# A change to a kernel

A Trainium2 kernel in Tile for eight cores. Each change is traced through the code before it is run; then its result is given, and at the end why.

## The inputs

From the reference program:

~~~python
D_MODEL = 2048
BATCH = 1
SEQ = 256
DEPTH = 1
CHUNK = 64
N_META = 16
CONV_WIDTH = D_MODEL // 2
CONV_GROUPS = 8
CONV_KERNEL = 31
HEAD_DIM = 128
N_DELTA_HEADS = (D_MODEL // 2) // HEAD_DIM
DELTA_WIDTH = N_DELTA_HEADS * HEAD_DIM
SHORT_CONV = 4
MIX_WIDTH = CONV_WIDTH + DELTA_WIDTH
N_GROUPS = 4
EXPERTS_PER_GROUP = 8
N_EXPERTS = N_GROUPS * EXPERTS_PER_GROUP
TOP_K = 2
D_EXPERT = 512
EPS = 1e-6
IN_COLS = 2 * CONV_WIDTH + 4 * DELTA_WIDTH + 2 * N_DELTA_HEADS
kernel_name = 'hybrid_conformer_deltanet_hmoe'
_drawn_inputs = setup_float32
def setup_float32(seed: int = 0) -> dict:
    key = jax.random.key(0)
    ks = jax.random.split(key, 24)
    f32 = jnp.float32
    def nrm(k, shape, scale):
        return jax.random.normal(k, shape, f32) * scale
    dt = jnp.exp(jax.random.uniform(ks[9], (DEPTH, N_DELTA_HEADS), f32, math.log(1e-3), math.log(1e-1)))
    return {
        'x': nrm(ks[0], (BATCH, SEQ, D_MODEL), 1.0),
        'meta': nrm(ks[1], (N_META, D_MODEL), 1.0),
        'attn_norm': 1.0 + nrm(ks[2], (DEPTH, D_MODEL), 0.02),
        'w_in': nrm(ks[3], (DEPTH, D_MODEL, IN_COLS), D_MODEL ** -0.5),
        'conv_dw_w': nrm(ks[4], (DEPTH, CONV_KERNEL, CONV_WIDTH), CONV_KERNEL ** -0.5),
        'conv_dw_b': nrm(ks[5], (DEPTH, CONV_WIDTH), 0.02),
        'conv_ln_g': 1.0 + nrm(ks[6], (DEPTH, CONV_WIDTH), 0.02),
        'conv_ln_b': nrm(ks[7], (DEPTH, CONV_WIDTH), 0.02),
        'short_conv_w': nrm(ks[8], (DEPTH, SHORT_CONV, 3 * DELTA_WIDTH), SHORT_CONV ** -0.5),
        'a_log': jnp.log(jax.random.uniform(ks[10], (DEPTH, N_DELTA_HEADS), f32, 1.0, 16.0)),
        'dt_bias': dt + jnp.log(-jnp.expm1(-dt)),
        'delta_norm_g': 1.0 + nrm(ks[11], (DEPTH, HEAD_DIM), 0.02),
        'w_out': nrm(ks[12], (DEPTH, MIX_WIDTH, D_MODEL), MIX_WIDTH ** -0.5),
        'ffn_norm': 1.0 + nrm(ks[13], (DEPTH, D_MODEL), 0.02),
        'w_group': nrm(ks[14], (DEPTH, D_MODEL, N_GROUPS), D_MODEL ** -0.5),
        'b_group': nrm(ks[15], (DEPTH, N_GROUPS), 0.01),
        'w_router': nrm(ks[16], (DEPTH, D_MODEL, N_EXPERTS), D_MODEL ** -0.5),
        'b_router': nrm(ks[17], (DEPTH, N_EXPERTS), 0.01),
        'w_gate': nrm(ks[18], (DEPTH, N_EXPERTS, D_MODEL, D_EXPERT), D_MODEL ** -0.5),
        'w_up': nrm(ks[19], (DEPTH, N_EXPERTS, D_MODEL, D_EXPERT), D_MODEL ** -0.5),
        'w_down': nrm(ks[20], (DEPTH, N_EXPERTS, D_EXPERT, D_MODEL), D_EXPERT ** -0.5),
        'final_norm': 1.0 + nrm(ks[21], (D_MODEL,), 0.02),
    }
def setup_float32(seed=0):
    import zlib
    import numpy as np
    out = dict(_drawn_inputs(seed))
    spreads = {}
    factors = {'attn_norm': 3.403,
     'conv_ln_g': 12.531,
     'conv_ln_b': 24.536,
     'delta_norm_g': 3.714,
     'ffn_norm': 2.875,
     'b_group': 177.141,
     'b_router': 5.294,
     'final_norm': 21.144,
     'conv_dw_b': 3.368}
    for name, (base, spread) in spreads.items():
        noise = np.random.default_rng([zlib.crc32(name.encode()), seed]).standard_normal(out[name].shape)
        drawn = base * np.exp(spread * noise) if base else spread * noise
        out[name] = jnp.asarray(drawn.astype(out[name].dtype))
    for name, factor in factors.items():
        out[name] = (out[name] * factor).astype(out[name].dtype)
    return out
def setup_inputs():
    return {k: jnp.asarray(v).astype(jnp.bfloat16) for k, v in setup_float32(0).items()}
~~~

## The kernel

This version passes the check below. Parts that the changes do not touch are left out, as marked.

~~~python
import numpy as np
import ml_dtypes
from concourse import mybir
import concourse.bass as bass
F32 = mybir.dt.float32
F16 = mybir.dt.float16
BF16 = mybir.dt.bfloat16
I32 = mybir.dt.int32
U32 = mybir.dt.uint32
ACT = mybir.ActivationFunctionType
ALU = mybir.AluOpType
AX = mybir.AxisListType
ALL8 = [list(range(8))]
S8 = ("core_a", "core_b", "hbm")
EPS = 1e-6
C = 128
W = 96
NOSYNC = mybir.DependencyInfo(mybir.DependencyClass.NoSync, mybir.DependencyReason.DATA)
SYNC = mybir.DependencyInfo(mybir.DependencyClass.Sync, mybir.DependencyReason.DATA)
def input_shard_spec():
    return {
        "conv_dw_w": (None, None, S8),
        "conv_dw_b": (None, S8),
        "conv_ln_g": (None, S8),
        "conv_ln_b": (None, S8),
        "w_router": (None, S8, None),
        "w_group": (None, S8, None),
        "a_log": (None, S8),
        "dt_bias": (None, S8),
        "w_out": (None, None, S8),
    }
def kernel(tc, ins, outs):
# ... lines 33 to 35 left out
    pid_sp = nc.sync.partition_id()
    pid_act = nc.scalar.partition_id()
    pid_dve = nc.vector.partition_id()
    def bc(ap, shape):
        return ap.broadcast_to(shape)
    ptab = nc.inline_tensor((1.0 * np.arange(8)).astype(np.float32).reshape(8, 1), name="pidtab")
    cst = tc.alloc_tile_pool(name="cst", bufs=1)
    wpool = tc.alloc_tile_pool(name="wpool", bufs=7)
    late = tc.alloc_tile_pool(name="late", bufs=1)
    ptp = tc.alloc_tile_pool(name="ptp", bufs=2, space=bass.MemoryType.PSUM)
    pmm = tc.alloc_tile_pool(name="pmm", bufs=4, space=bass.MemoryType.PSUM)
    pbk = tc.alloc_tile_pool(name="pbk", bufs=2, space=bass.MemoryType.PSUM)
    mx = tc.alloc_tile_pool(name="mx", bufs=1)
    def ps(shape, dt=F32, name="mm"):
        return pmm.tile(shape, dt, tag="mm", name=name)
    def pst_(shape, dt=F32, name="tp"):
        return ptp.tile(shape, dt, tag="tp", name=name)
    def slot16(name):
        return wpool.tile([128, 8192], BF16, tag="ws", name=name)
# ... lines 55 to 67 left out
    R_AN, R_SC = 0, 16
    R_FN, R_CW, R_CB, R_LG, R_LB, R_NG, R_FS = 28, 44, 75, 76, 77, 78, 79
    NV = 81
    vecA = mx.tile([16, 128], BF16, name="vecA")
    vecS = mx.tile([12, 128], BF16, name="vecS")
    warm2 = mx.tile([128, 512], BF16, name="warm2")
    w2_ = v.memset(warm2[:], 0.0)
    vecB = mx.tile([53, 128], BF16, name="vecB")
# ... lines 76 to 82 left out
    wbd = mx.tile([128, 16, 16], BF16, name="wbd")
    with nc.allow_non_contiguous_dma(reason="gate columns"):
        sy.dma_start(out=wbd[:], in_=ins["w_in"][0, :, 6144:6160].rearrange("(j p) c -> p j c", p=128))
    adt = cst.tile([128, 2], BF16, name="adt")
    GA, GB, Q, K, V, Z = range(6)
    def load_seg(sg):
        sy.dma_start(out=win[sg],
                     in_=ins["w_in"][0, :, bass.ds(pid_sp * 128 + 1024 * sg, 128)].rearrange("(j p) c -> p j c", p=128))
# ... lines 91 to 104 left out
    pidf = cst.tile([128, 1], F32, name="pidf")
    sy.dma_start(out=pidf[:], in_=ptab[bass.ds(pid_sp, 1), 0].partition_broadcast(128))
    wo = late.tile([128, 16, 256], BF16, tag="b8a", name="wo")
# ... lines 108 to 110 left out
    xres = late.tile([128, 2, 256], BF16, name="xres")
    sy.dma_start(out=xres[:], in_=ins["x"][0, :, bass.ds(pid_sp * 256, 256)].rearrange("(b p) d -> p b d", p=128))
    wrb = late.tile([128, 2, 36], BF16, name="wrb")
    sy.dma_start(out=wrb[:, :, 0:4], in_=ins["w_group"][0].rearrange("(j p) c -> p j c", p=128))
    sy.dma_start(out=wrb[:, :, 4:36], in_=ins["w_router"][0].rearrange("(j p) c -> p j c", p=128))
    biasb = late.tile([128, 36], BF16, name="biasb")
# ... lines 117 to 119 left out
    def wload(out_, in_, after=None):
        d = sy.dma_start(out=out_, in_=in_)
        k = 3 if deep[0] else 2
        if len(chain) >= k:
            tc.add_manual_dep(d.ins, chain[-k], SYNC, reason="bounded prefetch")
        if chain:
            tc.add_manual_dep(d.ins, chain[-1], NOSYNC, reason="order")
        if after is not None:
            tc.add_manual_dep(d.ins, after, SYNC, reason="exchange first")
        chain.append(d.ins.name)
    def load_gu(name, e, after=[None] * 4):
        w = slot16(f"{name}{e}")[:].rearrange("p (j f) -> p j f", j=16)
        for h in range(4):
            wload(w[:, 4 * h:4 * h + 4, :],
                  ins[name][0, bass.ds(pid_sp + 8 * e, 1), 512 * h:512 * h + 512, :].rearrange("o (j p) f -> p (o j) f", p=128), after[h])
        return w
    def load_dn(n):
        w = slot16(f"wd{n}")[:].rearrange("p (e j f) -> p e j f", e=4, j=4)
        for e in range(4):
            wload(w[:, e], ins["w_down"][0, bass.ds(pid_sp + 8 * e, 1), :, 512 * n:512 * n + 512].rearrange("o (j p) f -> p (o j) f", p=128))
        return w
    WG, WU = [None] * 4, [None] * 4
# ... lines 142 to 145 left out
    def inorder(r):
        if last_pe[0] is not None:
            tc.add_manual_dep(r.ins, last_pe[0], NOSYNC, reason="PE order")
        last_pe[0] = r.ins.name
        return r
    def mm(out_, lhsT, rhs, start=True, stop=True):
        return inorder(pe.matmul(out_, lhsT=lhsT, rhs=rhs, start=start, stop=stop))
    def tr(out_, in_, ident):
        return inorder(pe.transpose(out_, in_, ident))
    def psb(shape, dt=F32, name="bk"):
        return pbk.tile(shape, dt, tag="bk", name=name)
    onef = cst.tile([128, 128], F32, name="onef")
    g.memset(onef[:], 1.0)
    idf = cst.tile([128, 128], F32, name="idf")
    idb = cst.tile([128, 128], BF16, name="idb")
    id16 = cst.tile([128, 128], F16, name="id16")
    for t_ in (idb, idf, id16):
        g.affine_select(out=t_[:], in_=onef[:], pattern=[[-1, 128]], compare_op=ALU.is_equal, fill=0.0, base=0, channel_multiplier=1)
    upf = cst.tile([128, 128], F32, name="upf")
    g.affine_select(out=upf[:], in_=onef[:], pattern=[[1, 128]], compare_op=ALU.is_ge, fill=0.0, base=0, channel_multiplier=-1)
    zf = mx.tile([128, 128], F32, tag="zt", bufs=1, name="zf")
    g.memset(zf[:], 0.0)
    neg = mx.tile([128, 128], F32, name="neg")
    g.affine_select(out=neg[:], in_=zf[:], pattern=[[1, 128]], compare_op=ALU.is_ge, fill=-1e30, base=0, channel_multiplier=-1)
    pos = mx.tile([128, 128], F32, name="pos")
    g.affine_select(out=pos[:], in_=zf[:], pattern=[[-1, 128]], compare_op=ALU.is_ge, fill=1e30, base=-1, channel_multiplier=1)
    bd = {b: mx.tile([128, 128], F16, name=f"bd{b}") for b in (16, 32, 64)}
    sel_tmp = mx.tile([128, 128], F32, tag="zt", bufs=1, name="sel_tmp")
# ... lines 174 to 179 left out
    bdsu = mx.tile([128, 128], F32, name="bdsu")
# ... lines 181 to 183 left out
    DM = {}
    for b, hi, lo in ((32, bd[32], bd[16]), (64, bd[64], bd[32])):
        DM[b] = mx.tile([128, 128], F16, name=f"dm{b}")
        g.tensor_tensor(out=DM[b][:], in0=lo[:], in1=hi[:], op=ALU.subtract)
    DM[128] = mx.tile([128, 128], F16, name="dm128")
    g.tensor_scalar(out=DM[128][:], in0=bd[64][:], scalar1=-1.0, scalar2=None, op0=ALU.add)
    nbd16 = mx.tile([128, 128], F16, name="nbd16")
    g.tensor_scalar(out=nbd16[:], in0=bd[16][:], scalar1=-1.0, scalar2=None, op0=ALU.mult)
    onem = cst.tile([128, 128], F32, name="onem")
    v.memset(onem[:], 1.0 / 128.0)
    oneb = cst.tile([128, 128], BF16, name="oneb")
    v.memset(oneb[:], 1.0)
    epst = cst.tile([128, 3], F32, name="epst")
    for k_, e_ in enumerate((EPS, EPS * EPS * 128.0, 4 * EPS)):
        v.memset(epst[:, k_:k_ + 1], e_)
    mhalf = cst.tile([128, 3], F32, name="mhalf")
    v.memset(mhalf[:], -0.5)
    def rsq(dst, src, scale, eps, shape, nm, after=None):
        x = cst.tile(shape, F32, name=nm + "x")
        i_ = v.tensor_scalar(out=x[:], in0=src, scalar1=scale, scalar2=eps, op0=ALU.mult, op1=ALU.add)
        if after is not None:
            tc.add_manual_dep(i_.ins, after.ins.name, NOSYNC, reason="order")
        return g.tensor_tensor(out=dst, in0=x[:], in1=mhalf[:, 0:shape[1]], op=ALU.pow)
    def rsq_wide(dst, p, eps):
        k = [EPS, EPS * EPS * 128.0, 4 * EPS].index(eps)
        return s.activation(out=dst, in_=p, func=ACT.Abs_reciprocal_sqrt, bias=epst[:, k:k + 1])
    for _ in range(12):
        wp = pst_([128, 512], name="wp")
        mm(wp[:], warm2[:, 0:128], warm2[:])
    NPE = 11
    T_PE = list(range(0, NPE))
    T_DV = list(range(NPE, 24))
    T_PO = list(range(24, 31))
    s.preload_act_table_set("natural_log_exp_and_others")
    ss = mx.tile([128, 3], F32, name="ss")
# ... lines 219 to 222 left out
    tc.add_manual_dep(r0_.ins, w2_.ins.name, NOSYNC, reason="order")
    r1_ = s.activation(out=junk[:, 1, :], in_=xt[:, 1, :], func=ACT.Square, accum_out=ss[:, 2:3])
    vc = cst.tile([128, NV], F32, name="vc")
# ... lines 226 to 228 left out
        wp = pst_([128, 512], name="wp")
# ... lines 230 to 238 left out
        for jj in range(nj):
# ... lines 240 to 245 left out
    for j in range(16):
        if j in (7, 9, 11, 13, 15):
            prev_ = r1_ if j == 7 else last_uh
            last_uh = s.activation(out=uh[:, j, :], in_=pts[j], func=ACT.Copy, scale=vc[:, j:j + 1])
            tc.add_manual_dep(last_uh.ins, prev_.ins.name, NOSYNC, reason="order")
        else:
            prev_ = last_uv
            last_uv = v.tensor_scalar(out=uh[:, j, :], in0=pts[j], scalar1=vc[:, j:j + 1], scalar2=None, op0=ALU.mult)
            tc.add_manual_dep(last_uv.ins, prev_.ins.name, NOSYNC, reason="order")
    pvS_ = s.activation(out=vc[:, 16:28], in_=pvS[:], func=ACT.Copy)
    tc.add_manual_dep(pvS_.ins, last_uh.ins.name, NOSYNC, reason="order")
    rc = mx.tile([128, 3], F32, name="rc")
    rc_ = rsq(rc[:], ss[:], 1.0 / 2048, EPS, [128, 3], "r1", last_uv)
    for k in (4, 5, 6, 7, 8, 9, 10, 11, 0, 1, 2, 3):
        d_ = g.tensor_scalar(out=dsc[:, k, :], in0=idb[:], scalar1=vc[:, R_SC + k:R_SC + k + 1], scalar2=None, op0=ALU.mult)
        tc.add_manual_dep(d_.ins, rc_.ins.name, NOSYNC, reason="order")
    dr = mx.tile([128, 272], F32, tag="w1", bufs=1, name="dr")
# ... lines 263 to 265 left out
    OFF = [0, 16, 144]
    for _ in range(3):
        wp = psb([128, 512], name="wp")
# ... lines 269 to 273 left out
    def inproj(sg, two, p):
        for j in range(16):
            yield lambda j=j: mm(p[:], win[sg][:, j, :], uh[:, j, :], start=(j == 0), stop=(j == 15 and not two))
    def inproj_lo(sg, p):
        for j in range(16):
            yield lambda j=j: mm(p[:], win[sg][:, j, :], ul[:, j, :], start=False, stop=(j == 15))
    def run(it):
        for f in it:
            f()
# ... lines 283 to 299 left out
    bg = mx.tile([128, 3, 16], F32, name="bg")
    v.tensor_tensor(out=bg[:], in0=pbd[:], in1=bc(rc[:].unsqueeze(2), [128, 3, 16]), op=ALU.mult)
    adf = mx.tile([128, 2], F32, name="adf")
    tc.add_manual_dep(v.tensor_copy(adf[:], adt[:]).ins, last_dr.ins.name, NOSYNC, reason="order")
    bdt = mx.tile([128, 2, 3], F32, name="bdt")
    v.tensor_copy(bdt[:, 1, :], bg[:, :, bass.ds(pid_dve + 8, 1)].rearrange("p b c -> p (b c)"))
    v.tensor_scalar(out=bdt[:, 0, :], in0=bg[:, :, bass.ds(pid_dve, 1)].rearrange("p b c -> p (b c)"), scalar1=-80.0, scalar2=None, op0=ALU.max)
    m16 = mx.tile([128, 1], F32, name="m16")
    g.tensor_copy(m16[:], bd[16][:, 0:1])
    nega = mx.tile([128, 1], F32, name="nega")
    tc.add_manual_dep(s.activation(out=nega[:], in_=adf[:, 0:1], func=ACT.Exp).ins, last_uh.ins.name, NOSYNC, reason="order")
    t1 = mx.tile([128, 3], F32, name="t1")
    s.activation(out=t1[:], in_=bdt[:, 1, :], func=ACT.Abs, bias=adf[:, 1:2])
    t2 = mx.tile([128, 3], F32, name="t2")
    s.activation(out=t2[:], in_=t1[:], func=ACT.Exp, scale=-1.0)
    beta = mx.tile([128, 3], F32, name="beta")
    s.activation(out=beta[:], in_=bdt[:, 0, :], func=ACT.Exp, scale=-1.0)
    t3 = mx.tile([128, 3], F32, name="t3")
    ln_ = s.activation(out=t3[:], in_=t2[:], func=ACT.Ln, bias=1.0)
    def preload(name, after):
        i_ = s.preload_act_table_set(name)
        tc.add_manual_dep(i_.ins, after.ins.name, NOSYNC, reason="order")
        return i_
    preload("exp_and_others", ln_)
    gl = mx.tile([128, 3], F32, name="gl")
# ... lines 325 to 331 left out
    def short_pp(p, qi):
        pp = mx.tile([128, 275], F16, name=f"pp{qi}")
        g.memset(pp[:, 0:3], 0.0)
        v.tensor_tensor(out=pp[:, 3:275], in0=p[:], in1=rB[:], op=ALU.mult)
        return pp
    def short_conv(c, pp, qi):
        for k in range(4):
            yield lambda k=k: mm(c[:], dsc[:, 4 * qi + k, :], pp[:, k:k + 272], start=(k == 0), stop=(k == 3))
    def short_silu(c, qi):
        if qi != 1:
            y = mx.tile([128, 272], F16, name=f"y{qi}")
            s.activation(out=y[:], in_=c[:], func=ACT.Silu)
            return y
        th = mx.tile([128, 272], F32, tag="th", bufs=2, name=f"th{qi}")
        s.activation(out=th[:], in_=c[:], func=ACT.Tanh, scale=0.5)
        y = mx.tile([128, 272], F16, name=f"y{qi}")
        v.scalar_tensor_tensor(out=y[:], in0=th[:], scalar=1.0, in1=c[:], op0=ALU.add, op1=ALU.mult)
        return y
    res = {}
    UL = [12, 13, 14, 15] + list(range(12))
    def ul_part(j0, j1):
        for j in UL[j0:j1]:
            u_ = v.scalar_tensor_tensor(out=ul[:, j, :], in0=pts[j], scalar=vc[:, j:j + 1], in1=uh[:, j, :], op0=ALU.mult, op1=ALU.subtract)
            tc.add_manual_dep(u_.ins, last_uv.ins.name, SYNC, reason="order")
    def bulk_gen():
# ... lines 357 to 361 left out
        bB = mx.tile([128, 272], F32, name="bB")
# ... lines 363 to 365 left out
        aB = mx.tile([128, 272], F32, tag="w1", bufs=1, name="aB")
# ... lines 367 to 370 left out
        yhi = mx.tile([128, 286], BF16, name="yhi")
        ylo = mx.tile([128, 286], BF16, name="ylo")
        s.activation(out=yhi[:], in_=y32[:], func=ACT.Copy)
        g.tensor_tensor(out=ylo[:], in0=y32[:], in1=yhi[:], op=ALU.subtract)
        cb2 = mx.tile([128, 1], F32, name="cb2")
        v.tensor_scalar(out=cb2[:], in0=vc[:, R_CB:R_CB + 1], scalar1=2.0, scalar2=None, op0=ALU.mult)
        accD = mx.tile([128, 256], F32, name="accD")
        accP = mx.tile([128, 256], F32, name="accP")
        for i, k in enumerate(T_PO):
# ... lines 380 to 382 left out
            else:
                tmpP = mx.tile([128, 256], F32, tag="tmpP", bufs=2, name=f"tmpP{k}")
# ... lines 385 to 403 left out
        cv = mx.tile([128, 256], F32, tag="g1", bufs=4, name="cv")
# ... lines 405 to 411 left out
        cvc = mx.tile([128, 256], F32, tag="g1", bufs=4, name="cvc")
        v.tensor_tensor(out=cvc[:], in0=cv[:], in1=pmu[:], op=ALU.subtract)
        cs = mx.tile([128, 256], F32, tag="g1", bufs=4, name="cs")
# ... lines 415 to 424 left out
        zr = mx.tile([128, 256], F32, name="zr")
        v.tensor_tensor(out=zr[:], in0=pZ_[:, 16:272], in1=rB[:, 16:272], op=ALU.mult)
        zg = mx.tile([128, 256], F32, name="zg")
        s.activation(out=zg[:], in_=zr[:], func=ACT.Silu)
        res.update(zg=zg, cvc=cvc, pvr=pvr)
    def dv_taps(a, b):
        for i in range(a, b):
            k = T_DV[i]
            w = vc[:, R_CW + k:R_CW + k + 1]
            if i == 0:
                v.tensor_scalar(out=res["accD"][:], in0=res["y32"][:, k:k + 256], scalar1=w, scalar2=res["cb2"][:], op0=ALU.mult, op1=ALU.add)
            else:
                v.scalar_tensor_tensor(out=res["accD"][:], in0=res["y32"][:, k:k + 256], scalar=w, in1=res["accD"][:], op0=ALU.mult, op1=ALU.add)
    bulk = bulk_gen()
    def fill(n):
        for _ in range(n):
            f = next(bulk, None)
            if f is None:
                return
            f()
    pgc = pst_([128, 3], name="pgc")
    mm(pgc[:], upf[:], gl[:])
    gc = mx.tile([128, 3], F32, name="gc")
# ... lines 448 to 457 left out
    sqk = mx.tile([128, 272], BF16, name="sqk")
# ... lines 459 to 469 left out
    df = mx.tile([128, 3, 128], F32, tag="ua", bufs=1, name="df")
    v.tensor_tensor(out=df[:], in0=pgb[:], in1=bc(gc[:].unsqueeze(2), [128, 3, 128]), op=ALU.subtract)
    decT = xD[:, 0:384].rearrange("p (b c) -> p b c", b=3)
    decS = mx.tile([128, 3, 128], F32, name="decS")
    v.tensor_tensor(out=decS[:], in0=df[:], in1=bc(pos[:].unsqueeze(1), [128, 3, 128]), op=ALU.max)
    exps = [s.activation(out=decS[:], in_=decS[:], func=ACT.Exp, scale=-1.0)]
    kss = mx.tile([128, 3], F32, name="kss")
    v.tensor_scalar(out=kss[:], in0=pss[:], scalar1=4 * EPS, scalar2=None, op0=ALU.add)
    kr = mx.tile([128, 3], F32, name="kr")
    g.tensor_tensor(out=kr[:], in0=kss[:], in1=mhalf[:], op=ALU.pow)
    br2 = mx.tile([128, 3], F32, name="br2")
# ... lines 481 to 488 left out
    egc = mx.tile([128, 3], F32, name="egc")
    exps.append(s.activation(out=egc[:], in_=gc[:], func=ACT.Exp))
    kdc = mx.tile([128, 3], F32, name="kdc")
    kdc_ = s.activation(out=kdc[:], in_=df[:, :, 127], func=ACT.Exp)
    ld_ = preload("silu_and_others", kdc_)
    for x_ in exps:
        tc.add_manual_dep(ld_.ins, x_.ins.name, NOSYNC, reason="order")
    bgc = mx.tile([128, 3], F32, name="bgc")
    g.tensor_tensor(out=bgc[:], in0=br2[:], in1=egc[:], op=ALU.mult)
    hbeta = mx.tile([128, 3], F32, name="hbeta")
    g.tensor_tensor(out=hbeta[:], in0=beta[:], in1=kr[:], op=ALU.mult)
    DSm = {}
    for b in (32, 64, 128):
        DSm[b] = mx.tile([128, 2, 128], F16, name=f"DSm{b}")
# ... lines 503 to 505 left out
    P = mx.tile([128, 3, 128], F16, tag="P", bufs=3, name="P0")
# ... lines 507 to 511 left out
    Qm = mx.tile([128, 3, 128], F16, tag="Q", bufs=3, name="Q0")
    v.tensor_copy(Qm[:], pQT[:])
    Gs = mx.tile([128, 2, 128], F16, name="Gs")
    for b in range(2):
        s.activation(out=Gs[:, b], in_=pG[:, 1 + b, :], func=ACT.Copy, scale=br2[:, 1 + b:2 + b])
    E = {}
    for b in (32, 64, 128):
        E[b] = mx.tile([128, 2, 128], F16, name=f"E{b}")
# ... lines 520 to 523 left out
    kbg = mx.tile([128, 3, 128], F16, name="kbg")
    kd = mx.tile([128, 2, 128], F16, name="kd")
# ... lines 526 to 532 left out
    X = mx.tile([128, 3, 128], F16, tag="X", bufs=2, name="X1")
    v.tensor_tensor(out=X[:], in0=P[:], in1=idB, op=ALU.add)
    Zt = mx.tile([128, 3, 128], F16, tag="Z", bufs=2, name="Z1")
    v.tensor_tensor(out=Zt[:], in0=Qm[:], in1=idB, op=ALU.add)
    def mmn(p, lhs, rhs, n):
        for b in range(n):
            mm(p[:, b, :], lhs[:, b, :], rhs[:, b, :])
    def acc2(name, base, lhs, rhs, n):
        p = ps([128, n, 128], name=name)
        for b in range(n):
            mm(p[:, b, :], id16[:], base[:, b, :], start=True, stop=False)
            mm(p[:, b, :], lhs[:, b, :], rhs[:, b, :], start=False, stop=True)
        return p
    def upd(name, base, lhs, rhs, n):
        p = ps([128, n, 128], name=name)
        for b in range(n):
            mm(p[:, b, :], id16[:], base[:, b, :], start=True, stop=False)
            mm(p[:, b, :], lhs[:, b, :], rhs[:, b, :], start=False, stop=True)
        return p
    def square(st, P, Qm):
        pP = ps([128, 3, 128], name=f"pP{st}")
        mmn(pP, Qm, P, 3)
        pQ = ps([128, 3, 128], name=f"pQ{st}")
        mmn(pQ, P, Qm, 3)
        P2 = mx.tile([128, 3, 128], F16, tag="P", bufs=3, name=f"P{st + 1}")
        s.activation(out=P2[:], in_=pP[:], func=ACT.Copy)
        Q2 = mx.tile([128, 3, 128], F16, tag="Q", bufs=3, name=f"Q{st + 1}")
        v.tensor_copy(Q2[:], pQ[:])
        return P2, Q2
    def update(st, X, Zt, P, Qm):
        pX = upd(f"pX{st}", X, Qm, X, 3)
        X2 = mx.tile([128, 3, 128], F16, tag="X", bufs=2, name=f"X{st + 2}")
        v.tensor_copy(X2[:], pX[:])
        pZ = upd(f"pZ{st}", Zt, P, Zt, 3)
        Z2 = mx.tile([128, 3, 128], F16, tag="Z", bufs=2, name=f"Z{st + 2}")
        s.activation(out=Z2[:], in_=pZ[:], func=ACT.Copy)
        return X2, Z2
# ... lines 570 to 572 left out
    X, Zt = update(0, X, Zt, Pa, Qa)
    fill(2)
    Pc, Qc = square(2, Pb, Qb)
    X, Zt = update(1, X, Zt, Pb, Qb)
    fill(2)
    X, Zt = update(2, X, Zt, Pc, Qc)
    fill(8)
    ZM = Zt
    vn = mx.tile([128, 3, 128], F16, name="vn")
    vb = mx.tile([128, 3, 128], F16, name="vb")
    S = [None] * 2
    def meta_state():
# ... lines 585 to 596 left out
        S[0] = mx.tile([128, 128], F16, name="S0")
        s.activation(out=S[0][:], in_=pS0[:], func=ACT.Copy)
    X = X[:, 1:3, :]
    Zt = Zt[:, 1:3, :]
    for i, b in enumerate((32, 64, 128)):
        pp_ = ps([128, 2, 128], name=f"pp{b}")
        mmn(pp_, E[b], Zt, 2)
        Pp = mx.tile([128, 2, 128], F16, tag="Pp", bufs=2, name=f"Pp{b}")
# ... lines 605 to 611 left out
        Zn = mx.tile([128, 2, 128], F16, tag="Zn", bufs=2, name=f"Zn{b}")
        v.tensor_copy(Zn[:], pz[:])
        if b != 128:
# ... lines 615 to 617 left out
            Xn = mx.tile([128, 2, 128], F16, tag="Xn", bufs=2, name=f"Xn{b}")
            s.activation(out=Xn[:], in_=px[:], func=ACT.Copy)
            X = Xn[:]
# ... lines 621 to 629 left out
    ZT = [ZM[:, 0, :], Zt[:, 0, :], Zt[:, 1, :]]
# ... lines 631 to 633 left out
    nwT = mx.tile([128, 2, 128], F16, name="nwT")
# ... lines 635 to 639 left out
    intraT = mx.tile([128, 2, 128], F16, name="intraT")
    v.tensor_tensor(out=intraT[:], in0=pqk[:], in1=decT[:, 1:3, :], op=ALU.mult)
    qdT = mx.tile([128, 2, 128], F16, name="qdT")
    g.tensor_tensor(out=qdT[:], in0=yq[:, 16:272].rearrange("p (b t) -> p b t", b=2), in1=egB[:, 1:3, :], op=ALU.mult)
    qsq = mx.tile([128, 256], BF16, name="qsq")
    s.activation(out=qsq[:], in_=yq[:, 16:272], func=ACT.Square, scale=float(np.sqrt(128.0 * EPS)))
    fill(3)
    for b in (1, 2):
# ... lines 648 to 652 left out
        if b == 1:
            pst1 = ps([128, 128], name="pS1")
            mm(pst1[:], kd[:, 1, :], vn[:, 1, :])
            S[1] = mx.tile([128, 128], F16, name="S1")
            v.scalar_tensor_tensor(out=S[1][:], in0=S[0][:], scalar=egB[:, 1, 127:128], in1=pst1[:], op0=ALU.mult, op1=ALU.add)
            fill(5)
    po = ps([128, 2, 128], name="po")
# ... lines 660 to 663 left out
    def conv_tail():
        cvc, pvr = res["cvc"], res["pvr"]
        cr = mx.tile([128, 256], F32, tag="g1", bufs=4, name="cr")
        rsq_wide(cr[:], pvr[:], 4 * EPS)
        v.tensor_tensor(out=cvc[:], in0=cvc[:], in1=cr[:], op=ALU.mult)
        m32 = mx.tile([128, 256], F32, tag="g1", bufs=4, name="m32")
        s.activation(out=m32[:], in_=cvc[:], func=ACT.Silu, scale=vc[:, R_LG:R_LG + 1], bias=vc[:, R_LB:R_LB + 1])
        v.tensor_copy(mixc[:, 0, :], m32[:])
        v.tensor_tensor(out=mixc[:, 1, :], in0=m32[:], in1=mixc[:, 0, :], op=ALU.subtract)
        return cc.remote_dma_broadcast_einops(ec[:], mixc[:], remote_sem=sem_c, repeat="R p c t -> S p R c t")
    mixd = late.tile([128, 256], F16, name="mixd")
    mixc = late.tile([128, 2, 256], BF16, name="mixc")
    ed = late.tile([128, 8, 256], F16, tag="b4", name="ed")
    ec = late.tile([128, 8, 2, 256], BF16, tag="b8b", name="ec")
    e2 = late.tile([128, 2, 8, 256], BF16, tag="e2", name="e2")
    el = late.tile([128, 8, 74], F32, name="el")
# ... lines 680 to 685 left out
    osq = mx.tile([128, 256], BF16, name="osq")
# ... lines 687 to 690 left out
    of = mx.tile([128, 256], F32, name="of")
    v.scalar_tensor_tensor(out=of[:], in0=pof, scalar=vc[:, R_NG:R_NG + 1], in1=zg[:], op0=ALU.mult, op1=ALU.mult)
    orr = mx.tile([128, 256], F32, name="orr")
# ... lines 694 to 696 left out
    for i_ in range(14):
        wp = pst_([128, 512], name="wp2")
# ... lines 699 to 704 left out
    pmm = tc.alloc_tile_pool(name="pm2", bufs=6, space=bass.MemoryType.PSUM)
    mo = tc.alloc_tile_pool(name="mo", bufs=1)
# ... lines 707 to 716 left out
    h2 = late.tile([128, 2, 256], F32, name="h2")
    for b in range(2):
        v.tensor_tensor(out=h2[:, b, :], in0=ph[b][:], in1=xres[:, b, :], op=ALU.add)
    wrf = late.tile([128, 2, 36], F32, name="wrf")
    for j in range(2):
        w_ = v.tensor_scalar(out=wrf[:, j, :], in0=wrb[:, j, :], scalar1=vc[:, R_FS + j:R_FS + j + 1], scalar2=None, op0=ALU.mult)
        tc.add_manual_dep(w_.ins, last_mix.ins.name, NOSYNC, reason="DVE order")
# ... lines 724 to 727 left out
    h2T = mo.tile([128, 2, 2, 128], F32, tag="jt", name="h2T")
    v.tensor_copy(h2T[:, 0], ph2[:, 0])
    s.activation(out=h2T[:, 1], in_=ph2[:, 1], func=ACT.Copy)
    lgp = late.tile([128, 2, 37], F32, name="lgp")
    jk = mo.tile([128, 2, 256], F32, name="jk")
# ... lines 733 to 740 left out
    h2b = late.tile([128, 2, 256], BF16, name="h2b")
# ... lines 742 to 748 left out
    lg = mo.tile([128, 2, 37], F32, name="lg")
    lg_ = v.tensor_reduce(out=lg[:].rearrange("p b c -> p (b c)"), in_=el[:].rearrange("p r c -> p c r"), axis=AX.X, op=ALU.add)
    after = lg_.ins.name
# ... lines 752 to 754 left out
    for i_ in range(5):
        wp = pst_([128, 512], name="wp3")
        w_ = mm(wp[:], oneb[:], xres[:])
        if i_ == 0:
            tc.add_manual_dep(w_.ins, lg_.ins.name, SYNC, reason="order")
    r2 = mo.tile([128, 2], F32, name="r2")
    preload("exp_and_others", s.activation(out=r2[:], in_=lg[:, :, 36], func=ACT.Abs_reciprocal_sqrt, scale=1.0 / 2048, bias=epst[:, 0:1]))
    lo = mo.tile([128, 2, 36], F32, name="lo")
    for b in range(2):
        v.scalar_tensor_tensor(out=lo[:, b, :], in0=lg[:, b, 0:36], scalar=r2[:, b:b + 1], in1=biasb[:], op0=ALU.mult, op1=ALU.add)
    gm = mo.tile([128, 2], F32, name="gm")
    v.tensor_reduce(out=gm[:], in_=lo[:, :, 0:4], axis=AX.X, op=ALU.max)
    pen = mo.tile([128, 2, 4], F32, name="pen")
    for b in range(2):
        pen_ = v.tensor_scalar(out=pen[:, b], in0=lo[:, b, 0:4], scalar1=gm[:, b:b + 1], scalar2=-1e30, op0=ALU.is_lt, op1=ALU.mult)
    gd = mo.tile([128, 2, 4], F32, name="gd")
    gd_ = v.tensor_tensor(out=gd[:], in0=lo[:, :, 0:4], in1=bc(gm[:].unsqueeze(2), [128, 2, 4]), op=ALU.subtract)
    ge = mo.tile([128, 2, 4], F32, name="ge")
    s.activation(out=ge[:], in_=gd[:], func=ACT.Exp)
    le = mo.tile([128, 2, 4, 8], F32, name="le")
    tc.add_manual_dep(gd_.ins, pen_.ins.name, NOSYNC, reason="order")
    v.tensor_tensor(out=le[:], in0=lo[:, :, 4:36].rearrange("p b (g e) -> p b g e", g=4), in1=bc(pen[:].unsqueeze(3), [128, 2, 4, 8]), op=ALU.add)
    top = mo.tile([128, 2, 8], F32, name="top")
    idx = mo.tile([128, 2, 8], U32, name="idx")
# ... lines 779 to 781 left out
    iot4 = mo.tile([128, 4], F32, name="iot4")
    g.iota(iot4[:], pattern=[[8, 4]], base=0, channel_multiplier=0, allow_small_or_imprecise_dtypes=True)
    g.tensor_scalar(out=iot4[:], in0=iot4[:], scalar1=pidf[:], scalar2=None, op0=ALU.add)
    iotC = mo.tile([128, C], F32, name="iotC")
    g.iota(iotC[:], pattern=[[1, C]], base=1, channel_multiplier=0, allow_small_or_imprecise_dtypes=True)
    upb = mo.tile([128, 128], BF16, name="upb")
    g.tensor_copy(upb[:], upf[:])
    oh = mo.tile([128, 2, 2, 4], F32, name="oh")
    v.tensor_tensor(out=oh[:], in0=bc(idx[:, :, 0:2].unsqueeze(3), [128, 2, 2, 4]),
                    in1=bc(iot4[:].unsqueeze(1).unsqueeze(1), [128, 2, 2, 4]), op=ALU.is_equal)
    mk = mo.tile([128, 2, 4], BF16, name="mk")
    v.tensor_tensor(out=mk[:], in0=oh[:, :, 0], in1=oh[:, :, 1], op=ALU.add)
    pr = ps([128, 2, 4], name="pr")
    pc = ps([128, 9], name="pc")
    thr = mo.tile([128, 9], BF16, name="thr")
    g.memset(thr[:, 0:4], 0.0)
    g.memset(thr[:, 4:5], -C / 128.0)
    g.memset(thr[:, 5:9], -W / 128.0)
    mm(pr[:], upb[:], mk[:], start=True, stop=False)
    mm(pr[:, 1, :], oneb[:], mk[:, 0, :], start=False, stop=False)
    for e in range(3):
        for b in range(2):
            mm(pr[:, :, e + 1:4], oneb[:], bc(mk[:, b, e:e + 1].unsqueeze(1), [128, 2, 3 - e]), start=False, stop=(e == 2 and b == 1))
    mm(pc[:], oneb[:], thr[:], start=True, stop=False)
    for b in range(2):
        mm(pc[:, 5:9], oneb[:], mk[:, b, :], start=False, stop=False)
    for e in range(4):
        for b in range(2):
            mm(pc[:, e + 1:5], oneb[:], bc(mk[:, b, e:e + 1], [128, 4 - e]), start=False, stop=(e == 3 and b == 1))
    slot4 = mo.tile([128, 2, 4], F32, name="slot4")
    v.tensor_tensor(out=slot4[:], in0=pr[:], in1=mk[:], op=ALU.mult)
    slot = mo.tile([128, 2], F32, name="slot")
    v.tensor_reduce(out=slot[:], in_=slot4[:], axis=AX.X, op=ALU.add)
    sel = mo.tile([128, 2, C], F16, name="sel")
    for b in range(2):
        se_ = v.tensor_scalar(out=sel[:, b], in0=iotC[:], scalar1=slot[:, b:b + 1], scalar2=r2[:, b:b + 1], op0=ALU.is_equal, op1=ALU.mult)
    over = mo.tile([1, 1], I32, name="over")
    ov_ = v.tensor_reduce(out=over[:], in_=pc[0:1, 4:9], axis=AX.X, op=ALU.max)
    tc.add_manual_dep(ov_.ins, se_.ins.name, NOSYNC, reason="order")
    ET = mybir.EngineType
    too_many = nc.values_load(over[0:1, 0:1], engines=[ET.DVE, ET.PE, ET.Activation, ET.SP],
                              skip_runtime_bounds_check_because="compared with 0 only")
    def token_weights(sfx, after=None):
        pg = mo.tile([128, 2], F32, name="pg" + sfx)
        i0 = v.tensor_reduce(out=pg[:], in_=ge[:], axis=AX.X, op=ALU.add)
        v.reciprocal(pg[:], pg[:])
        w12 = mo.tile([128, 2, 2], F32, name="w12" + sfx)
        dv = mo.tile([128, 2], F32, name="dv" + sfx)
        i1 = v.tensor_tensor(out=dv[:], in0=top[:, :, 1], in1=top[:, :, 0], op=ALU.subtract)
        if after is not None:
            for i_ in (i0, i1):
                tc.add_manual_dep(i_.ins, after.ins.name, NOSYNC, reason="order")
        ev = mo.tile([128, 2], F32, name="ev" + sfx)
        ev_ = s.activation(out=ev[:], in_=dv[:], func=ACT.Exp)
        v.tensor_scalar(out=dv[:], in0=ev[:], scalar1=1.0, scalar2=None, op0=ALU.add)
        v.reciprocal(dv[:], dv[:])
        v.tensor_tensor(out=w12[:, :, 0], in0=dv[:], in1=pg[:], op=ALU.mult)
        v.tensor_tensor(out=w12[:, :, 1], in0=w12[:, :, 0], in1=ev[:], op=ALU.mult)
        ow = mo.tile([128, 2, 2, 4], F32, name="ow" + sfx)
        v.tensor_tensor(out=ow[:].rearrange("p b k e -> p (b k) e"), in0=oh[:].rearrange("p b k e -> p (b k) e"),
                        in1=bc(w12[:].rearrange("p b k -> p (b k)").unsqueeze(2), [128, 4, 4]), op=ALU.mult)
        return ow, ev_
    e2f = e2[:].rearrange("p b r t -> p b (r t)")
    def overflow():
        ow, _ = token_weights("o")
        wov = mo.tile([128, 2, 4], F32, name="wov")
        v.tensor_tensor(out=wov[:], in0=ow[:, :, 0, :], in1=ow[:, :, 1, :], op=ALU.add)
        ov1 = mo.tile([128, 2, 4], F32, name="ov1")
        v.tensor_tensor(out=ov1[:], in0=slot4[:], in1=bc(pc[:, 0:4].unsqueeze(1), [128, 2, 4]), op=ALU.subtract)
        v.tensor_scalar(out=ov1[:], in0=ov1[:], scalar1=float(W), scalar2=None, op0=ALU.is_gt)
        ov2 = mo.tile([128, 2, 4], F32, name="ov2")
        v.tensor_scalar(out=ov2[:], in0=slot4[:], scalar1=float(C), scalar2=None, op0=ALU.is_gt)
        v.tensor_tensor(out=ov1[:], in0=ov1[:], in1=ov2[:], op=ALU.max)
        v.tensor_tensor(out=wov[:], in0=wov[:], in1=ov1[:], op=ALU.mult)
        dg = mo.tile([128, 2, 128], F16, name="dg")
        for b in range(2):
            v.tensor_scalar(out=dg[:, b], in0=id16[:], scalar1=r2[:, b:b + 1], scalar2=None, op0=ALU.mult)
        ug2 = late.tile([128, 16, 256], F16, tag="b8b", name="ug2")
        for j in range(16):
            pq = ps([128, 2, 128], name=f"pq{j}")
            for b in range(2):
                mm(pq[:, b], e2f[:, b, 128 * j:128 * j + 128], dg[:, b])
            s.activation(out=ug2[:, j, :].rearrange("p (b t) -> p b t", b=2), in_=pq[:], func=ACT.Copy, scale=vc[:, R_FN + j:R_FN + j + 1])
        hidO = mo.tile([128, 4, 4, 256], F16, tag="hidT", name="hidO")
        def stage(src, nm):
            w = mo.tile([128, 4, 512], BF16, tag="stg", bufs=2, name=nm)
            sy.dma_start(out=w[:], in_=src.rearrange("o (j p) f -> p (o j) f", p=128))
            return w
        for e in range(4):
            pgu = []
            for nm in ("w_gate", "w_up"):
                pp2 = [ps([128, 512], name=f"po{nm}{e}{b}") for b in range(2)]
                for h in range(4):
                    w = stage(ins[nm][0, bass.ds(pid_sp + 8 * e, 1), 512 * h:512 * h + 512, :], f"so{nm}{e}{h}")
                    for jj in range(4):
                        j = 4 * h + jj
                        for b in range(2):
                            mm(pp2[b][:], ug2[:, j, 128 * b:128 * b + 128], w[:, jj, :], start=(j == 0), stop=(j == 15))
                pgu.append(pp2)
            for b in range(2):
                to = mo.tile([128, 512], F32, tag="te", bufs=2, name=f"to{e}{b}")
                s.activation(out=to[:], in_=pgu[0][b][:], func=ACT.Silu)
                ho = mo.tile([128, 512], F16, tag="y", bufs=2, name=f"ho{e}{b}")
                v.scalar_tensor_tensor(out=ho[:], in0=pgu[1][b][:], scalar=wov[:, b, e:e + 1], in1=to[:], op0=ALU.mult, op1=ALU.mult)
                pt_ = ptp.tile([128, 4, 128], F16, tag="tp", name=f"pho{e}{b}")
                for f in range(4):
                    tr(pt_[:, f, :], ho[:, 128 * f:128 * f + 128], id16[:])
                v.tensor_copy(hidO[:, e, :, 128 * b:128 * b + 128], pt_[:])
        for n in range(4):
            pp2 = [ps([128, 512], name=f"pyo{n}{b}") for b in range(2)]
            for e in range(4):
                w = stage(ins["w_down"][0, bass.ds(pid_sp + 8 * e, 1), :, 512 * n:512 * n + 512], f"sd{n}{e}")
                for f in range(4):
                    for b in range(2):
                        mm(pp2[b][:], hidO[:, e, f, 128 * b:128 * b + 128], w[:, f, :], start=(e == 0 and f == 0), stop=(e == 3 and f == 3))
            for b in range(2):
                v.tensor_copy(fb[:, b, 512 * n:512 * n + 512], pp2[b][:])
    fb = late.tile([128, 2, 2048], F16, tag="b8a", name="fb")
    g.memset(fb[:].rearrange("p b c -> p (b c)"), 0.0)
    with tc.If(too_many > 0):
        overflow()
    ow, ev_ = token_weights("", se_)
    preload("silu_and_others", ev_)
    wt = mo.tile([128, 2, 4], F16, name="wt")
    v.tensor_tensor(out=wt[:], in0=ow[:, :, 0, :], in1=ow[:, :, 1, :], op=ALU.add)
    sel01 = mo.tile([128, 2, C], F16, name="sel01")
    for b in range(2):
        v.tensor_scalar(out=sel01[:, b], in0=iotC[:], scalar1=slot[:, b:b + 1], scalar2=None, op0=ALU.is_equal)
    PW = C + W
    ug = mo.tile([128, 16, PW], F16, name="ug")
    g.memset(ug[:, :, C:PW], 0.0)
    wB = mo.tile([128, 4, PW], F16, name="wB")
    g.memset(wB[:, :, C:PW], 0.0)
    hidT = mo.tile([128, 4, 4, PW], F16, tag="hidT", name="hidT")
    g.memset(hidT[:].rearrange("p e f c -> p (e f c)"), 0.0)
    for q in range(4):
        pgt = ps([128, 4, C], name=f"pgt{q}")
        for jj in range(4):
            j = 4 * q + jj
            for b in range(2):
                pe_last = pe.matmul(pgt[:, jj, :], lhsT=e2f[:, b, 128 * j:128 * j + 128], rhs=sel[:, b], start=(b == 0), stop=(b == 1))
        for jj in range(4):
            j = 4 * q + jj
            gcol = vc[:, R_FN + j:R_FN + j + 1]
            if j % 2:
                s.activation(out=ug[:, j, 0:C], in_=pgt[:, jj, :], func=ACT.Copy, scale=gcol)
            else:
                v.tensor_scalar(out=ug[:, j, 0:C], in0=pgt[:, jj, :], scalar1=gcol, scalar2=None, op0=ALU.mult)
    cnt = mo.tile([1, 3], I32, name="cnt")
    v.tensor_scalar(out=cnt[:], in0=pc[0:1, 1:4], scalar1=float(C), scalar2=None, op0=ALU.min)
    first = [0] + [nc.values_load(cnt[0:1, e:e + 1], engines=[ET.DVE], min_val=0, max_val=C,
                                  skip_runtime_bounds_check_because="a count of tokens, at most C after the min above") for e in range(3)]
    e2own = mo.tile([128, 4, 2, 64], BF16, name="e2own")
    v.tensor_copy(e2own[:].rearrange("p n b c -> p b n c"),
                  e2f.rearrange("p b (n c) -> p b n c", n=4)[:, :, :, bass.ds(pid_dve * 64, 64)])
    pwb = ps([128, 4, C], name="pwb")
    for e in range(4):
        for b in range(2):
            mm(pwb[:, e, :], bc(wt[:, b, e:e + 1], [128, 128]), sel01[:, b], start=(b == 0), stop=(b == 1))
    s.activation(out=wB[:, :, 0:C], in_=pwb[:], func=ACT.Copy)
    selT = mo.tile([128, 2, 128], F16, name="selT")
    pst = ptp.tile([128, 2, 128], F16, tag="tp", name="pst")
    for b in range(2):
        pe.transpose(pst[:, b, :], sel01[:, b], id16[:])
    s.activation(out=selT[:], in_=pst[:], func=ACT.Copy)
    rin = late.tile([128, 4, 8, 2, 64], BF16, tag="b8b", name="rin")
    fa = late.tile([128, 4, 8, 66], F32, tag="e2", name="fa")
    col2 = tc.collective(replica_groups=ALL8, shared_outs=[rin[:], fa[:]], sems=8, stream="out")
    c2 = col2.__enter__()
    WD = []
    for e in range(4):
        off = first[e]
        win_ = (lambda t: t[:, :, bass.ds(off, W)]) if e else (lambda t: t[:, :, 0:W])
        if e:
            uw = mo.tile([128, 16, W], F16, tag="uw", bufs=2, name=f"uw{e}")
            v.tensor_copy(uw[:], win_(ug))
        else:
            uw = win_(ug)
        pgu = [ps([128, 4, W], name=f"pg{q}{e}") for q in range(2)]
        for q, w in ((0, WG[e]), (1, WU[e])):
            for f in range(4):
# ... lines 963 to 966 left out
        te = mo.tile([128, 4, W], F32, tag="te", bufs=2, name=f"te{e}")
# ... lines 968 to 976 left out
    gown = mo.tile([128, 4, 64], BF16, name="gown")
    with nc.allow_non_contiguous_dma(reason="own columns"):
        for n in range(4):
            gl_ = sy.dma_start(out=gown[:, n, :], in_=ins["final_norm"][bass.ds(pid_sp * 64 + 512 * n, 64)].partition_broadcast(128))
            tc.add_manual_dep(gl_.ins, after, SYNC, reason="exchange first")
    fo = late.tile([128, 2, 4, 8, 64], BF16, tag="b8a", name="fo")
    sent = {}
    def rs_piece(n):
# ... lines 985 to 989 left out
        h3f = mo.tile([128, 66], F32, tag="h3", bufs=2, name=f"h3{n}")
# ... lines 991 to 997 left out
    jf = mo.tile([128, 2, 64], F32, name="jf")
    for n in range(4):
        wd = WD[n]
        py = ps([128, 512], name=f"py{n}")
# ... lines 1002 to 1004 left out
        y = mo.tile([128, 512], F16, tag="y", bufs=2, name=f"y{n}")
        s.activation(out=y[:], in_=py[:], func=ACT.Copy)
        acc = mo.tile([128, 2, 512], BF16, tag="acc", bufs=2, name=f"acc{n}")
# ... lines 1008 to 1026 left out
    fsum = mo.tile([128, 2], F32, name="fsum")
    v.tensor_reduce(out=fsum[:], in_=fa[:, :, :, 64:66].rearrange("p n r b -> p b n r"), axis=AX.XY, op=ALU.add)
    rf = mo.tile([128, 2], F32, name="rf")
# ... lines 1030 to 1044 left out
~~~

## The check

Each version is built for the chip and then run in the instruction-level simulator with its race detector on. The run must end, and the outputs must be finite and agree with the reference within bounds. A version can fail by a data race, a semaphore race, a deadlock, NaN or inf, wrong values, a read of memory that it has not written, or a refusal by the build. The simulator fills memory that was never written with NaN and refuses most reads of bytes that still belong to an earlier tile. Tile gives a tile its slot at its first write; tiles of one tag take their slots in the order in which the code first writes them, while other ready work may be reordered; a deadlock over slots is found when the kernel is built. The race detector takes semaphore waits and drains, with what follows from them, as order. Queue order serves between TensorE's matmuls and transposes, except in the row-tile case below; on another engine it does not order a compute instruction's write after an earlier compute instruction's read, whatever the distance. It also counts as data races, when nothing orders them, two engines on one PSUM bank and 32-partition quadrant, reads included; two matmuls from different row tiles of one tiling mode into one bank and quadrant; and two Pool instructions in which different Q7 cores both read or both write the same 16 partitions, the cores being counted from each operand's start partition. A wait on an engine's compute instruction covers its earlier compute instructions. Most reads of SBUF or PSUM bytes last written under another tensor's name are refused, padding included.

## Change 1, to the kernel above

~~~diff
--- before.py
+++ after.py
@@ -808,18 +808,27 @@
     for e in range(4):
         for b in range(2):
             mm(pc[:, e + 1:5], oneb[:], bc(mk[:, b, e:e + 1], [128, 4 - e]), start=False, stop=(e == 3 and b == 1))
-    slot4 = mo.tile([128, 2, 4], F32, name="slot4")
-    v.tensor_tensor(out=slot4[:], in0=pr[:], in1=mk[:], op=ALU.mult)
-    slot = mo.tile([128, 2], F32, name="slot")
-    v.tensor_reduce(out=slot[:], in_=slot4[:], axis=AX.X, op=ALU.add)
-    sel = mo.tile([128, 2, C], F16, name="sel")
-    for b in range(2):
-        se_ = v.tensor_scalar(out=sel[:, b], in0=iotC[:], scalar1=slot[:, b:b + 1], scalar2=r2[:, b:b + 1], op0=ALU.is_equal, op1=ALU.mult)
+    for i_ in range(5):
+        wp = pst_([128, 512], name="wp4")
+        mm(wp[:], oneb[:], xres[:])
     over = mo.tile([1, 1], I32, name="over")
     ov_ = v.tensor_reduce(out=over[:], in_=pc[0:1, 4:9], axis=AX.X, op=ALU.max)
-    tc.add_manual_dep(ov_.ins, se_.ins.name, NOSYNC, reason="order")
+    slot4 = mo.tile([128, 2, 4], F32, name="slot4")
+    s4_ = v.tensor_tensor(out=slot4[:], in0=pr[:], in1=mk[:], op=ALU.mult)
+    slot = mo.tile([128, 2], F32, name="slot")
+    sl_ = v.tensor_reduce(out=slot[:], in_=slot4[:], axis=AX.X, op=ALU.add)
+    tc.add_manual_dep(ov_.ins, s4_.ins.name, NOSYNC, reason="order")
+    tc.add_manual_dep(sl_.ins, ov_.ins.name, NOSYNC, reason="order")
+    sel = mo.tile([128, 2, C], F16, name="sel")
+    for b in range(2):
+        se_ = v.tensor_scalar(out=sel[:, b], in0=iotC[:], scalar1=slot[:, b:b + 1], scalar2=r2[:, b:b + 1], op0=ALU.is_equal, op1=ALU.mult)
+    cnt = mo.tile([1, 3], I32, name="cnt")
+    cn_ = v.tensor_scalar(out=cnt[:], in0=pc[0:1, 1:4], scalar1=float(C), scalar2=None, op0=ALU.min)
+    tc.add_manual_dep(cn_.ins, se_.ins.name, NOSYNC, reason="order")
+    basef = mo.tile([128, 4], F32, name="basef")
+    s.activation(out=basef[:], in_=pc[:, 0:4], func=ACT.Copy)
     ET = mybir.EngineType
-    too_many = nc.values_load(over[0:1, 0:1], engines=[ET.DVE, ET.PE, ET.Activation, ET.SP],
+    too_many = nc.values_load(over[0:1, 0:1], engines=[ET.DVE, ET.PE, ET.Activation, ET.SP, ET.Pool],
                               skip_runtime_bounds_check_because="compared with 0 only")
     def token_weights(sfx, after=None):
         pg = mo.tile([128, 2], F32, name="pg" + sfx)
@@ -847,7 +856,7 @@
         wov = mo.tile([128, 2, 4], F32, name="wov")
         v.tensor_tensor(out=wov[:], in0=ow[:, :, 0, :], in1=ow[:, :, 1, :], op=ALU.add)
         ov1 = mo.tile([128, 2, 4], F32, name="ov1")
-        v.tensor_tensor(out=ov1[:], in0=slot4[:], in1=bc(pc[:, 0:4].unsqueeze(1), [128, 2, 4]), op=ALU.subtract)
+        v.tensor_tensor(out=ov1[:], in0=slot4[:], in1=bc(basef[:].unsqueeze(1), [128, 2, 4]), op=ALU.subtract)
         v.tensor_scalar(out=ov1[:], in0=ov1[:], scalar1=float(W), scalar2=None, op0=ALU.is_gt)
         ov2 = mo.tile([128, 2, 4], F32, name="ov2")
         v.tensor_scalar(out=ov2[:], in0=slot4[:], scalar1=float(C), scalar2=None, op0=ALU.is_gt)
@@ -862,40 +871,40 @@
             for b in range(2):
                 mm(pq[:, b], e2f[:, b, 128 * j:128 * j + 128], dg[:, b])
             s.activation(out=ug2[:, j, :].rearrange("p (b t) -> p b t", b=2), in_=pq[:], func=ACT.Copy, scale=vc[:, R_FN + j:R_FN + j + 1])
-        hidO = mo.tile([128, 4, 4, 256], F16, tag="hidT", name="hidO")
         def stage(src, nm):
             w = mo.tile([128, 4, 512], BF16, tag="stg", bufs=2, name=nm)
             sy.dma_start(out=w[:], in_=src.rearrange("o (j p) f -> p (o j) f", p=128))
             return w
-        for e in range(4):
+        with tc.For_i(0, 4) as e:
             pgu = []
             for nm in ("w_gate", "w_up"):
-                pp2 = [ps([128, 512], name=f"po{nm}{e}{b}") for b in range(2)]
+                pp2 = [ps([128, 512], name=f"po{nm}{b}") for b in range(2)]
                 for h in range(4):
-                    w = stage(ins[nm][0, bass.ds(pid_sp + 8 * e, 1), 512 * h:512 * h + 512, :], f"so{nm}{e}{h}")
+                    w = stage(ins[nm][0, bass.ds(pid_sp + 8 * e, 1), 512 * h:512 * h + 512, :], f"so{nm}{h}")
                     for jj in range(4):
                         j = 4 * h + jj
                         for b in range(2):
-                            mm(pp2[b][:], ug2[:, j, 128 * b:128 * b + 128], w[:, jj, :], start=(j == 0), stop=(j == 15))
+                            pe.matmul(pp2[b][:], lhsT=ug2[:, j, 128 * b:128 * b + 128], rhs=w[:, jj, :], start=(j == 0), stop=(j == 15))
                 pgu.append(pp2)
+            hidO = mo.tile([128, 4, 256], F16, tag="hidT", name="hidO")
             for b in range(2):
-                to = mo.tile([128, 512], F32, tag="te", bufs=2, name=f"to{e}{b}")
+                to = mo.tile([128, 512], F32, tag="te", bufs=2, name=f"to{b}")
                 s.activation(out=to[:], in_=pgu[0][b][:], func=ACT.Silu)
-                ho = mo.tile([128, 512], F16, tag="y", bufs=2, name=f"ho{e}{b}")
-                v.scalar_tensor_tensor(out=ho[:], in0=pgu[1][b][:], scalar=wov[:, b, e:e + 1], in1=to[:], op0=ALU.mult, op1=ALU.mult)
-                pt_ = ptp.tile([128, 4, 128], F16, tag="tp", name=f"pho{e}{b}")
+                ho = mo.tile([128, 512], F16, tag="y", bufs=2, name=f"ho{b}")
+                v.tensor_tensor(out=to[:], in0=to[:], in1=pgu[1][b][:], op=ALU.mult)
+                v.tensor_tensor(out=ho[:], in0=to[:], in1=bc(wov[:, b, bass.ds(e, 1)], [128, 512]), op=ALU.mult)
+                pt_ = ptp.tile([128, 4, 128], F16, tag="tp", name=f"pho{b}")
                 for f in range(4):
-                    tr(pt_[:, f, :], ho[:, 128 * f:128 * f + 128], id16[:])
-                v.tensor_copy(hidO[:, e, :, 128 * b:128 * b + 128], pt_[:])
-        for n in range(4):
-            pp2 = [ps([128, 512], name=f"pyo{n}{b}") for b in range(2)]
-            for e in range(4):
-                w = stage(ins["w_down"][0, bass.ds(pid_sp + 8 * e, 1), :, 512 * n:512 * n + 512], f"sd{n}{e}")
-                for f in range(4):
-                    for b in range(2):
-                        mm(pp2[b][:], hidO[:, e, f, 128 * b:128 * b + 128], w[:, f, :], start=(e == 0 and f == 0), stop=(e == 3 and f == 3))
-            for b in range(2):
-                v.tensor_copy(fb[:, b, 512 * n:512 * n + 512], pp2[b][:])
+                    pe.transpose(pt_[:, f, :], ho[:, 128 * f:128 * f + 128], id16[:])
+                v.tensor_copy(hidO[:, :, 128 * b:128 * b + 128], pt_[:])
+            for n in range(4):
+                w = stage(ins["w_down"][0, bass.ds(pid_sp + 8 * e, 1), :, 512 * n:512 * n + 512], f"sd{n}")
+                for b in range(2):
+                    py = ps([128, 512], name=f"pyo{n}{b}")
+                    for f in range(4):
+                        pe.matmul(py[:], lhsT=hidO[:, f, 128 * b:128 * b + 128], rhs=w[:, f, :], start=(f == 0), stop=(f == 3))
+                    fbn = fb[:, b, 512 * n:512 * n + 512]
+                    v.tensor_tensor(out=fbn, in0=fbn, in1=py[:], op=ALU.add)
     fb = late.tile([128, 2, 2048], F16, tag="b8a", name="fb")
     g.memset(fb[:].rearrange("p b c -> p (b c)"), 0.0)
     with tc.If(too_many > 0):
@@ -927,8 +936,6 @@
                 s.activation(out=ug[:, j, 0:C], in_=pgt[:, jj, :], func=ACT.Copy, scale=gcol)
             else:
                 v.tensor_scalar(out=ug[:, j, 0:C], in0=pgt[:, jj, :], scalar1=gcol, scalar2=None, op0=ALU.mult)
-    cnt = mo.tile([1, 3], I32, name="cnt")
-    v.tensor_scalar(out=cnt[:], in0=pc[0:1, 1:4], scalar1=float(C), scalar2=None, op0=ALU.min)
     first = [0] + [nc.values_load(cnt[0:1, e:e + 1], engines=[ET.DVE], min_val=0, max_val=C,
                                   skip_runtime_bounds_check_because="a count of tokens, at most C after the min above") for e in range(3)]
     e2own = mo.tile([128, 4, 2, 64], BF16, name="e2own")
~~~

### Trace

1. The hunks in order.
 - Hunk 1a adds five warm matmuls into `wp4`, tag "tp" (2 banks), from `oneb` and `xres`.
 - Hunk 1b creates `ov_` ahead of `slot4` and replaces its edge on `se_` by the order `s4_`, `ov_`, `sl_`.
 - Hunk 1c moves `cnt` up, with an edge on `se_`.
 - Hunk 1d adds `basef` [128,4] F32, written by ScalarE from `pc[:, 0:4]`.
 - Hunk 1e adds `ET.Pool` to the load of `too_many`.
 - Hunk 2 makes `ov1` read `basef` in place of PSUM.
 - Hunk 3 rolls the expert loop into `tc.For_i(0, 4)`, shrinks `hidO` to [128,4,256], drops `mm`/`tr` ordering inside, and adds each expert's down product into `fb`.
 - Hunk 4 deletes the old place of `cnt`.

2. `wp4`: `mm(wp[:], oneb[:], xres[:])`. The moving operand is 2 x 256 = 512 bf16 columns and the output is 512 fp32, one 2 KiB bank. `xres` was loaded by DMA and `oneb` set by memset; both have earlier readers. Tag "tp" has two slots. Trips 0 and 1 take one each, and trip 2 needs trip 0's release. No reader holds a `wp`, so its release hangs only on its own matmul. The next "tp" users are `pt_` inside the branch and `pst` after it. No earlier "tp" tile waits on a later one. Closed.

3. DVE order. `tc.add_manual_dep(ov_.ins, s4_.ins.name, ...)` points from an instruction created earlier to one created later. Does that close a cycle? `s4_` needs `pr` and `mk`. `ov_` needs `pc` and `s4_`. `sl_` needs `slot4` and `ov_`. `se_` needs `slot`, `iotC`, `r2`. `cn_` needs `pc` and `se_`. Nothing that feeds `s4_` reads `over`, so the graph is acyclic: s4, ov, sl, se, se, cn. The edge is by name and is drawn at compile time, so creation order is not what decides it. `over`, `slot4` and `slot` carry separate default tags, so no slot order opposes the edge either. The dependence of `slot` on `slot4` is a true read-after-write that Tile gives its own wait, so the inserted `ov_` need not supply one.

4. `pc` now has readers on two engines: DVE in `ov_` (columns 4 to 8, partition 0) and `cn_` (columns 1 to 3), and ScalarE in `basef` (columns 0 to 3, all partitions). Can two reads meet in one bank and quadrant? The Trainium skill's PSUM page says that even two reads by different engines collide there. All three reads name one tensor, `pc`, and Tile serializes any same-bank pair of two engines within a tensor. Closed by that tracker. Writers: `mm(pc[:], oneb[:], thr[:], start=True, stop=False)` covers all nine columns, so column 0 holds 0 and columns 1 to 3 hold running counts before any read. `wp4` lies in another pool and so in other banks.

5. Values of `over`, `cnt` and `basef`. `over` is the same reduction over `pc[0:1, 4:9]`. `cnt` is the same `min` with C. Its registers are loaded after the branch by `first = [0] + [nc.values_load(cnt[0:1, e:e + 1], engines=[ET.DVE] ...`. `cnt` is a tile of its own, and nothing in the branch writes it. `basef` is an fp32 copy of the columns that `ov1` formerly read, and Copy is a filler function in every activation set. `bc(basef[:].unsqueeze(1), [128, 2, 4])` is [128,1,4] widened in the middle, matching `slot4`. `basef` is written outside the branch, before the read inside.

6. Rolled loop and engines. By default the back edge of a `For_i` joins all engines in barriers. If Pool skipped the branch test while the others looped, a barrier could wait for ever. `engines=[ET.DVE, ET.PE, ET.Activation, ET.SP, ET.Pool]` now gives Pool the condition too, so all five take the same path on one core. There is no exchange between cores inside `overflow`, so cores may differ in path. Closed by that line.

7. Loop indices. On e = 0, 1, 3 the SP index `pid_sp + 8 * e` gives, for core 7, experts 7, 15, 31; `N_EXPERTS` is 32. On DVE, `wov[:, b, bass.ds(e, 1)]` gives columns 0, 1, 3 of 4 as [128,1], widened to 512. These are the columns that `wov[:, b, e:e + 1]` took in the unrolled form. Inside the loop `pe.matmul` and `pe.transpose` carry no manual edges. `last_pe` stays at the last `pq` matmul, in the same branch, and the next user, `pwb`, comes later in code.

8. Slots in one trip. "mm" has six banks. Gate takes two and up takes two. They are read by `to` and the in-place product. The eight `py` tiles follow, each read by one add into `fb`; `py` n=0, b=0 and b=1 fit in the remaining two, and later ones follow those releases. `pr` is last read by `s4_` and `pc` by `cn_`/`basef`, all before the branch or independent of it, so neither holds a slot on something inside. "stg" has two slots: the trip writes 8 + 4 = 12 tiles, each freed by its matmuls. "te" and "y" have two slots and two tiles per trip. "hidT" has one slot: `hidO` is freed by the last down matmul, the back edge is a barrier, and `hidT` follows after the branch. No hold and wait was found.

9. Arithmetic and first writes in the loop. Per trip, `hidO` gets columns 0:128 and 128:256 for all four f before `py` reads them. `py` starts at f=0 and stops at f=3. Then `v.tensor_tensor(out=fbn, in0=fbn, in1=py[:], op=ALU.add)` adds to bytes that `g.memset(fb[:]...)` set to zero under the name `fb`. After e=3 the sum has all four experts, as the single 16-matmul group had, with F16 rounding at each add. Each output has one PSUM input: `pgu[1][b]` in the product, `py` in the add. Is an F16 add refused as low-precision accumulation? It is an elementwise `tensor_tensor`, the same kind of operation as the BF16 write of `mk`, not a reduction.

10. `hidO` and transposes. The F16 `pt_` holds 4 x 128 elements per partition, dense and even, so transposed 2-byte pairs land on aligned words. The largest "hidT" tile falls from 8192 bytes to 4 x 4 x 224 x 2 = 7168. `basef` adds 16 bytes before padding, so space shrinks.

11. How far does the branch run? `pc` column 4 is the total over the core's four experts less 128, and columns 5 to 8 each count less 96. An average core has 256 x 2 / 8 = 64 assignments. The build covers the branch in any case; whether the simulator enters it depends on the routing. The loop's semaphore resets inside an `If` are Tile's own work, and no printed line adds a manual semaphore there.

12. Weighing. No certain fault was found. The riskiest new access is ScalarE's read of `pc` beside the DVE reads, closed by Tile's serialization of one tensor's bank. Next come the barrier loop inside the branch, closed by `ET.Pool` in the load, and the forward edge `ov_` to `s4_`, which is acyclic. The forecast is a pass, with remaining doubt over the nested loop at build.

Verdict before the run: it passes the check (chance of passing: 77 in 100).

### Result

The version passed the check.

## Why change 1 passed

A near version deadlocked:

~~~text
concourse.bass_interp.DeadlockException: Deadlock detected!
Tile pow_gate0_1375 (needed by I-1363, BassTileLoopBlock from kernel.py::873) is waiting for a slot of tag 'mm' of pool 'pm2' (bufs=6); only 1 of that tag's slots is held (by pc_1220), but this control-flow block can't start until as many are free as its body uses.
If the tiles on a line above must be live at the same time, raise bufs= for their tag or give some of them another tag.
Core 0, ins I-2710, BassTileRelease from test.py::544 deadlocked waiting for instruction I-1464, InstTensorTensor from kernel.py::890 to complete in instruction I-2710
[cut]
~~~

From that version to this one:

~~~diff
--- before.py
+++ after.py
@@ -823,6 +823,11 @@
     for b in range(2):
         se_ = v.tensor_scalar(out=sel[:, b], in0=iotC[:], scalar1=slot[:, b:b + 1], scalar2=r2[:, b:b + 1], op0=ALU.is_equal, op1=ALU.mult)
+    cnt = mo.tile([1, 3], I32, name="cnt")
+    cn_ = v.tensor_scalar(out=cnt[:], in0=pc[0:1, 1:4], scalar1=float(C), scalar2=None, op0=ALU.min)
+    tc.add_manual_dep(cn_.ins, se_.ins.name, NOSYNC, reason="order")
+    basef = mo.tile([128, 4], F32, name="basef")
+    s.activation(out=basef[:], in_=pc[:, 0:4], func=ACT.Copy)
     ET = mybir.EngineType
-    too_many = nc.values_load(over[0:1, 0:1], engines=[ET.DVE, ET.PE, ET.Activation, ET.SP],
+    too_many = nc.values_load(over[0:1, 0:1], engines=[ET.DVE, ET.PE, ET.Activation, ET.SP, ET.Pool],
                               skip_runtime_bounds_check_because="compared with 0 only")
     def token_weights(sfx, after=None):
@@ -852,5 +857,5 @@
         v.tensor_tensor(out=wov[:], in0=ow[:, :, 0, :], in1=ow[:, :, 1, :], op=ALU.add)
         ov1 = mo.tile([128, 2, 4], F32, name="ov1")
-        v.tensor_tensor(out=ov1[:], in0=slot4[:], in1=bc(pc[:, 0:4].unsqueeze(1), [128, 2, 4]), op=ALU.subtract)
+        v.tensor_tensor(out=ov1[:], in0=slot4[:], in1=bc(basef[:].unsqueeze(1), [128, 2, 4]), op=ALU.subtract)
         v.tensor_scalar(out=ov1[:], in0=ov1[:], scalar1=float(W), scalar2=None, op0=ALU.is_gt)
         ov2 = mo.tile([128, 2, 4], F32, name="ov2")
@@ -932,6 +937,4 @@
             else:
                 v.tensor_scalar(out=ug[:, j, 0:C], in0=pgt[:, jj, :], scalar1=gcol, scalar2=None, op0=ALU.mult)
-    cnt = mo.tile([1, 3], I32, name="cnt")
-    v.tensor_scalar(out=cnt[:], in0=pc[0:1, 1:4], scalar1=float(C), scalar2=None, op0=ALU.min)
     first = [0] + [nc.values_load(cnt[0:1, e:e + 1], engines=[ET.DVE], min_val=0, max_val=C,
                                   skip_runtime_bounds_check_because="a count of tokens, at most C after the min above") for e in range(3)]
~~~

The version holds because nothing still owns a bank of pool `pm2`, tag "mm", when the new `tc.For_i(0, 4)` block starts. The rule comes from the message: a control-flow block whose body uses no earlier tile of the tag cannot start until as many slots are free as its body uses, `bufs` at most. `bufs=6` is the limit. The body makes two gate, two up and eight `py` tiles in that tag, and the message shows that one held slot blocks it.

In the near version that slot was held by `pc_1220`, which had two late readers. `ov1` read `pc[:, 0:4]` inside the branch, and `cnt` read `pc[0:1, 1:4]` after it. The run shown removes both readers at once: in the near version `pc` is released after a read that stands behind the branch, while the loop inside the branch waits for that release.

Here `cnt` is written before the branch and `basef` copies the columns, so `bc(basef[:].unsqueeze(1), [128, 2, 4])` reads SBUF. All readers of `pc` now precede `tc.If(too_many > 0)`. `pr`, last read by `s4_`, is also free.

The kernel before the change read `pc` late too, but its expert loops were Python loops, with no loop block demanding its slots at once. I-1464 is likely one of the loop's `v.tensor_tensor` lines; the message does not name its operands.

On a chip. No chip run of this version is shown, and a pass in the simulator leaves that open.

The trace in hindsight. Step 8 decided it: `pc` is last read "by `cn_`/`basef`", before the branch, so no slot hangs on something inside. It counted slots tile by tile and did not have the rule that the loop block needs its slots free before it starts, so it went unseen that a single held bank is enough to block the loop. Step 12 ranked ScalarE's read of `pc` as the riskiest access; the near run shows that the release of `pc` was the place that breaks. The counts hold: twelve "stg" tiles per trip, 8192 bytes to 7168 for "hidT", 64 assignments on average. The pass settles the doubt over the nested loop at build, the F16 add and the edge from `ov_` to `s4_`. Whether the simulator entered the branch is not shown.

To carry over. When an unrolled body becomes a Tile loop block, count the slots its body uses in each tag, and, where the tag has none to spare, check that every tile of that tag made earlier that the body does not use has its last read before the block, including reads placed after the enclosing branch.
